# Storing the per-token query square sums to DRAM at the end of the chunk-preparation phase of the hybrid GDN and HGRN2 block

A Trainium2 kernel in Tile, reviewed for correctness before it was run.

## The reference

~~~python
import math
import jax
import jax.numpy as jnp
from jax import lax
import numpy as np
D_MODEL = 1024
BATCH = 1
SEQ = 2048
DEPTH = 1
CTX_LEN = 256
GRID_W = 64
A_HEADS = 4
A_DK = 128
A_DV = 128
A_CHUNK = 64
CONV_K = 5
B_HEADS = 4
B_DK = 128
B_DV = 128
B_CHUNK = 16
N_BRANCH = 2
A_QK = A_HEADS * A_DK
A_V = A_HEADS * A_DV
B_QK = B_HEADS * B_DK
B_V = B_HEADS * B_DV
CONV_DIM = 2 * A_QK + A_V
IN_SPLITS = (A_QK, A_QK, A_V, 2 * A_HEADS, 2 * A_HEADS, A_V,
             B_QK, B_QK, B_QK, B_V, B_V, N_BRANCH * D_MODEL)
D_IN = 2 * A_QK + 2 * A_V + 4 * A_HEADS + 3 * B_QK + 2 * B_V + N_BRANCH * D_MODEL
DEEPNORM_ALPHA = (2 * DEPTH) ** 0.25
DEEPNORM_BETA = (8 * DEPTH) ** -0.25
LN_EPS = 1e-6
RMS_EPS = 1e-6
L2_EPS = 1e-6
kernel_name = 'hybrid_gdn_hgrn2_dit_block'
def layer_norm(t):
    t = t.astype(jnp.float32)
    mu = jnp.mean(t, axis=-1, keepdims=True)
    var = jnp.mean(jnp.square(t - mu), axis=-1, keepdims=True)
    return (t - mu) * lax.rsqrt(var + LN_EPS)
def l2norm(t):
    return t * lax.rsqrt(jnp.sum(t * t, axis=-1, keepdims=True) + L2_EPS)
def rms_norm_gated(o, gain, gate):
    o = o * lax.rsqrt(jnp.mean(o * o, axis=-1, keepdims=True) + RMS_EPS) * gain
    return o.reshape(*o.shape[:-2], -1) * jax.nn.silu(gate)
def split_cols(z):
    out, start = [], 0
    for n in IN_SPLITS:
        out.append(z[..., start:start + n])
        start += n
    return out
def centred_dwconv(u, w):
    u = u.astype(jnp.float32)
    return lax.conv_general_dilated(
        u, w.astype(jnp.float32)[:, None, :], window_strides=(1,),
        padding=((CONV_K // 2, CONV_K // 2),),
        dimension_numbers=('NWC', 'WIO', 'NWC'), feature_group_count=u.shape[-1])
def to_colmajor(t, rows):
    bsz, rest = t.shape[0], t.shape[2:]
    return t.reshape(bsz, rows, GRID_W, *rest).swapaxes(1, 2).reshape(bsz, rows * GRID_W, *rest)
def from_colmajor(t, rows):
    bsz, rest = t.shape[0], t.shape[2:]
    return t.reshape(bsz, GRID_W, rows, *rest).swapaxes(1, 2).reshape(bsz, rows * GRID_W, *rest)
def _to_chunks(t, chunk):
    bsz, length, heads = t.shape[:3]
    t = t.reshape(bsz, length // chunk, chunk, heads, *t.shape[3:])
    return jnp.moveaxis(t, 3, 1)
def _from_chunks(o):
    n, bsz, heads, chunk, dv = o.shape
    return o.transpose(1, 0, 3, 2, 4).reshape(bsz, n * chunk, heads, dv)
def gdn_chunk_scan(q, k, v, g, beta, s0):
    dk = q.shape[-1]
    q, k, v = (_to_chunks(t, A_CHUNK) for t in (q, k, v))
    g, beta = _to_chunks(g, A_CHUNK), _to_chunks(beta, A_CHUNK)
    G = jnp.cumsum(g, axis=-1)
    idx = jnp.arange(A_CHUNK)
    incl = idx[:, None] >= idx[None, :]
    strict = idx[:, None] > idx[None, :]
    diff = G[..., :, None] - G[..., None, :]
    decay = jnp.where(incl, jnp.exp(jnp.where(incl, diff, 0.0)), 0.0)
    kb = k * beta[..., None]
    a_mat = jnp.where(strict, jnp.einsum('bhncd,bhnsd->bhncs', kb, k) * decay, 0.0)
    eye = jnp.eye(A_CHUNK, dtype=a_mat.dtype)
    rhs = jnp.concatenate([kb * jnp.exp(G)[..., None], v * beta[..., None]], axis=-1)
    sol = lax.linalg.triangular_solve(a_mat + eye, rhs, left_side=True, lower=True,
                                      unit_diagonal=True)
    w, u = sol[..., :dk], sol[..., dk:]
    attn = jnp.einsum('bhncd,bhnsd->bhncs', q, k) * decay
    qg = q * jnp.exp(G)[..., None]
    g_last = G[..., -1:]
    kd = k * jnp.exp(g_last - G)[..., None]
    xs = tuple(jnp.moveaxis(t, 2, 0) for t in (w, u, qg, attn, kd, jnp.exp(g_last[..., 0])))
    def step(S, inp):
        w_c, u_c, qg_c, attn_c, kd_c, gl_c = inp
        v_new = u_c - jnp.einsum('bhcd,bhdv->bhcv', w_c, S)
        o_c = jnp.einsum('bhcd,bhdv->bhcv', qg_c, S) + jnp.einsum('bhcs,bhsv->bhcv', attn_c, v_new)
        S = S * gl_c[..., None, None] + jnp.einsum('bhcd,bhcv->bhdv', kd_c, v_new)
        return S, o_c
    s_final, o = lax.scan(step, s0, xs)
    return _from_chunks(o), s_final
def gla_chunk_scan(q, k, v, g, s0):
    q, k, v, g = (_to_chunks(t, B_CHUNK) for t in (q, k, v, g))
    G = jnp.cumsum(g, axis=-2)
    idx = jnp.arange(B_CHUNK)
    incl = idx[:, None] >= idx[None, :]
    qg = q * jnp.exp(G)
    kg = k * jnp.exp(-G)
    attn = jnp.where(incl, jnp.einsum('bhncd,bhnsd->bhncs', qg, kg), 0.0)
    g_last = G[..., -1:, :]
    kd = k * jnp.exp(g_last - G)
    xs = tuple(jnp.moveaxis(t, 2, 0) for t in (qg, attn, v, kd, jnp.exp(g_last[..., 0, :])))
    def step(S, inp):
        qg_c, attn_c, v_c, kd_c, gl_c = inp
        o_c = jnp.einsum('bhcd,bhdv->bhcv', qg_c, S) + jnp.einsum('bhcs,bhsv->bhcv', attn_c, v_c)
        S = S * gl_c[..., :, None] + jnp.einsum('bhcd,bhcv->bhdv', kd_c, v_c)
        return S, o_c
    s_final, o = lax.scan(step, s0, xs)
    return _from_chunks(o), s_final
def prefix_scan(scan_fn, ctx_args, lat_args, s0, reverse):
    flip = (lambda t: jnp.flip(t, axis=1)) if reverse else (lambda t: t)
    o_ctx, s_ctx = scan_fn(*[flip(t) for t in ctx_args], s0)
    o_lat, _ = scan_fn(*[flip(t) for t in lat_args], s_ctx)
    return flip(o_ctx), flip(o_lat)
def project_stream(u, w_in_l, conv_w_l, a_log_l, dt_bias_l, lb_l):
    bsz, length, _ = u.shape
    (a_q, a_k, a_v, a_alpha, a_beta, a_gate,
     b_q, b_f_fwd, b_f_bwd, b_i, b_gate, merge) = split_cols(u @ w_in_l)
    qkv = jax.nn.silu(centred_dwconv(jnp.concatenate([a_q, a_k, a_v], axis=-1), conv_w_l))
    a_q = l2norm(qkv[..., :A_QK].reshape(bsz, length, A_HEADS, A_DK)) * A_DK ** -0.5
    a_k = l2norm(qkv[..., A_QK:2 * A_QK].reshape(bsz, length, A_HEADS, A_DK))
    a_v = qkv[..., 2 * A_QK:].reshape(bsz, length, A_HEADS, A_DV)
    a_g = -jnp.exp(a_log_l) * jax.nn.softplus(a_alpha.reshape(bsz, length, 2, A_HEADS) + dt_bias_l)
    a_b = jax.nn.sigmoid(a_beta.reshape(bsz, length, 2, A_HEADS))
    f_logit = jnp.stack([b_f_fwd, b_f_bwd], axis=2)
    f = lb_l + (1.0 - lb_l) * jax.nn.sigmoid(f_logit)
    b_g = jnp.log(f).reshape(bsz, length, 2, B_HEADS, B_DK)
    b_k = ((1.0 - lb_l) * jax.nn.sigmoid(-f_logit)).reshape(bsz, length, 2, B_HEADS, B_DK)
    b_q = jax.nn.silu(b_q).reshape(bsz, length, B_HEADS, B_DK) * B_DK ** -0.5
    b_i = b_i.reshape(bsz, length, B_HEADS, B_DV)
    return {'a_q': a_q, 'a_k': a_k, 'a_v': a_v, 'a_g': a_g, 'a_b': a_b, 'a_gate': a_gate,
            'b_q': b_q, 'b_k': b_k, 'b_g': b_g, 'b_i': b_i, 'b_gate': b_gate, 'merge': merge}
def merge_branches(o_a, o_b, p, a_norm_l, b_norm_l, w_a_out_l, w_b_out_l, w_out_l):
    y_a = rms_norm_gated(o_a, a_norm_l, p['a_gate']) @ w_a_out_l
    y_b = rms_norm_gated(o_b, b_norm_l, p['b_gate']) @ w_b_out_l
    gates = jax.nn.sigmoid(p['merge'].reshape(*p['merge'].shape[:-1], N_BRANCH, D_MODEL))
    return (gates[..., 0, :] * y_a + gates[..., 1, :] * y_b) @ w_out_l
def setup_inputs(seed: int = 0) -> dict:
    key = jax.random.key(seed)
    ks = jax.random.split(key, 20)
    f32 = jnp.float32
    def nrm(k, shape, scale):
        return jax.random.normal(k, shape, f32) * scale
    x = nrm(ks[0], (BATCH, SEQ, D_MODEL), 1.0)
    c = nrm(ks[1], (BATCH, D_MODEL), 1.0)
    ctx = nrm(ks[2], (BATCH, CTX_LEN, D_MODEL), 1.0)
    c_ctx = nrm(ks[3], (D_MODEL,), 1.0)
    w_mod = nrm(ks[4], (DEPTH, D_MODEL, 3 * D_MODEL), D_MODEL ** -0.5)
    b_mod = nrm(ks[5], (DEPTH, 3 * D_MODEL), 0.02)
    w_in = nrm(ks[6], (DEPTH, D_MODEL, D_IN), D_MODEL ** -0.5)
    conv_w = nrm(ks[7], (DEPTH, CONV_K, CONV_DIM), CONV_K ** -0.5)
    a_log = jnp.log(jax.random.uniform(ks[8], (DEPTH, 2, A_HEADS), f32, 1.0, 16.0))
    dt = jnp.exp(jax.random.uniform(ks[9], (DEPTH, 2, A_HEADS), f32, math.log(1e-3), math.log(1e-1)))
    dt_bias = dt + jnp.log(-jnp.expm1(-dt))
    lb_param = nrm(ks[10], (DEPTH + 1, 2, B_QK), 0.1)
    a_norm_g = 1.0 + nrm(ks[11], (DEPTH, A_DV), 0.02)
    b_norm_g = 1.0 + nrm(ks[12], (DEPTH, B_DV), 0.02)
    w_a_out = nrm(ks[13], (DEPTH, A_V, D_MODEL), DEEPNORM_BETA * A_V ** -0.5)
    w_b_out = nrm(ks[14], (DEPTH, B_V, D_MODEL), DEEPNORM_BETA * B_V ** -0.5)
    w_out = nrm(ks[15], (DEPTH, D_MODEL, D_MODEL), DEEPNORM_BETA * D_MODEL ** -0.5)
    ln_g = 1.0 + nrm(ks[16], (DEPTH, D_MODEL), 0.02)
    ln_b = nrm(ks[17], (DEPTH, D_MODEL), 0.02)
    return {'x': x, 'c': c, 'ctx': ctx, 'c_ctx': c_ctx, 'w_mod': w_mod, 'b_mod': b_mod,
            'w_in': w_in, 'conv_w': conv_w, 'a_log': a_log, 'dt_bias': dt_bias,
            'lb_param': lb_param, 'a_norm_g': a_norm_g, 'b_norm_g': b_norm_g,
            'w_a_out': w_a_out, 'w_b_out': w_b_out, 'w_out': w_out, 'ln_g': ln_g, 'ln_b': ln_b}
def reference(x, c, ctx, c_ctx, w_mod, b_mod, w_in, conv_w, a_log, dt_bias, lb_param,
              a_norm_g, b_norm_g, w_a_out, w_b_out, w_out, ln_g, ln_b):
    f32 = jnp.float32
    bsz = x.shape[0]
    rows = x.shape[1] // GRID_W
    lb_all = jnp.cumsum(jax.nn.softmax(lb_param.astype(f32), axis=0), axis=0)
    h_lat = x.astype(f32)
    h_ctx = ctx.astype(f32)
    s0_a = jnp.zeros((bsz, A_HEADS, A_DK, A_DV), f32)
    s0_b = jnp.zeros((bsz, B_HEADS, B_DK, B_DV), f32)
    cm = lambda t: to_colmajor(t, rows)
    for l in range(DEPTH):
        shift_l, scale_l, gate_l = jnp.split((jax.nn.silu(c) @ w_mod[l] + b_mod[l])[:, None, :], 3, axis=-1)
        shift_c, scale_c, gate_c = jnp.split(jax.nn.silu(c_ctx) @ w_mod[l] + b_mod[l], 3, axis=-1)
        u_lat = layer_norm(h_lat) * (1.0 + scale_l) + shift_l
        u_ctx = layer_norm(h_ctx) * (1.0 + scale_c) + shift_c
        pl = project_stream(u_lat, w_in[l], conv_w[l], a_log[l], dt_bias[l], lb_all[l])
        pc = project_stream(u_ctx, w_in[l], conv_w[l], a_log[l], dt_bias[l], lb_all[l])
        oa_ctx, oa_lat = 0.0, 0.0
        for d in range(2):
            o_c, o_l = prefix_scan(
                gdn_chunk_scan,
                (pc['a_q'], pc['a_k'], pc['a_v'], pc['a_g'][:, :, d], pc['a_b'][:, :, d]),
                (pl['a_q'], pl['a_k'], pl['a_v'], pl['a_g'][:, :, d], pl['a_b'][:, :, d]),
                s0_a, reverse=(d == 1))
            oa_ctx = oa_ctx + o_c
            oa_lat = oa_lat + o_l
        ob_ctx, ob_lat_cm = 0.0, 0.0
        for d in range(2):
            o_c, o_l = prefix_scan(
                gla_chunk_scan,
                (pc['b_q'], pc['b_k'][:, :, d], pc['b_i'], pc['b_g'][:, :, d]),
                (cm(pl['b_q']), cm(pl['b_k'][:, :, d]), cm(pl['b_i']), cm(pl['b_g'][:, :, d])),
                s0_b, reverse=(d == 1))
            ob_ctx = ob_ctx + o_c
            ob_lat_cm = ob_lat_cm + o_l
        ob_lat = from_colmajor(ob_lat_cm, rows)
        sub_lat = merge_branches(oa_lat, ob_lat, pl, a_norm_g[l], b_norm_g[l],
                                 w_a_out[l], w_b_out[l], w_out[l])
        if l < DEPTH - 1:
            sub_ctx = merge_branches(oa_ctx, ob_ctx, pc, a_norm_g[l], b_norm_g[l],
                                     w_a_out[l], w_b_out[l], w_out[l])
            h_ctx = layer_norm(DEEPNORM_ALPHA * h_ctx + gate_c * sub_ctx) * ln_g[l] + ln_b[l]
        h_lat = layer_norm(DEEPNORM_ALPHA * h_lat + gate_l * sub_lat) * ln_g[l] + ln_b[l]
    return h_lat.astype(x.dtype)
_first_inputs = setup_inputs
def setup_inputs(seed=0):
    import zlib
    import numpy as np
    out = dict(_first_inputs(seed))
    spreads = {}
    factors = {'ctx': 8.0,
     'c_ctx': 8.0,
     'b_mod': 8.0,
     'a_log': 3.944,
     'lb_param': 8.0,
     'a_norm_g': 8.0,
     'b_norm_g': 8.0,
     'ln_g': 2.861,
     'ln_b': 2.874}
    for name, (base, spread) in spreads.items():
        noise = np.random.default_rng([zlib.crc32(name.encode()), seed]).standard_normal(out[name].shape)
        drawn = base * np.exp(spread * noise) if base else spread * noise
        out[name] = jnp.asarray(drawn.astype(out[name].dtype))
    for name, factor in factors.items():
        out[name] = (out[name] * factor).astype(out[name].dtype)
    return out
_narrow_inputs = setup_inputs
def setup_inputs(seed=0):
    out = dict(_narrow_inputs(seed))
    wider = {'a_norm_g': 6.23, 'b_norm_g': 7.15, 'ln_g': 3.16, 'ln_b': 3.22}
    for name, times in wider.items():
        mean = out[name].mean()
        out[name] = (mean + times * (out[name] - mean)).astype(out[name].dtype)
    return out
_drawn_inputs = setup_inputs
def setup_inputs(seed=0):
    import zlib
    import numpy as np
    out = dict(_drawn_inputs(seed))
    spreads = {}
    factors = {}
    for name, (base, spread) in spreads.items():
        noise = np.random.default_rng([zlib.crc32(name.encode()), seed]).standard_normal(out[name].shape)
        drawn = base * np.exp(spread * noise) if base else spread * noise
        out[name] = jnp.asarray(drawn.astype(out[name].dtype))
    for name, factor in factors.items():
        out[name] = (out[name] * factor).astype(out[name].dtype)
    return out
~~~

## The kernel before

This version read memory that it had not written, or went out of bounds:

~~~text
RuntimeError: Attempt to read data for sbuf tensor sq_102 (id: 30) accessed memory that's partially uninitialized
~~~

Parts that the change does not touch are left out, as marked.

~~~python
from contextlib import ExitStack
import concourse.bass as bass
import concourse.tile as tile
from concourse import mybir
from concourse.masks import make_identity
from concourse._compat import with_exitstack
F32 = mybir.dt.float32
F32R = mybir.dt.float32r
U8 = mybir.dt.uint8
AF = mybir.ActivationFunctionType
ALU = mybir.AluOpType
PSUM = bass.MemoryType.PSUM
DRAM = bass.MemoryType.DRAM
P = 128
D = 1024
KB = D // P
SEQ = 2048
CTX = 256
TOK = SEQ + CTX
GW = 64
GR = SEQ // GW
H = 4
NC = TOK // P
NCC = CTX // P
GT = 512
NG = SEQ // GT
TAPS = 5
EPS = 1e-6
DN = 2.0 ** 0.25
QS = 128.0 ** -0.5
C_QKV, C_AB, C_GA = 0, 1536, 1552
C_BQ, C_FF, C_FB, C_BI, C_GB, C_MG = 2064, 2576, 3088, 3600, 4112, 4624
@with_exitstack
def block_kernel(ctx, tc, x, c, ctx_in, c_ctx, w_mod, b_mod, w_in, conv_w, a_log, dt_bias,
# ... lines 35 to 42 left out
    NEARLY = 3
    cp = ctx.enter_context(tc.tile_pool(name="cp", bufs=1))
    dr = ctx.enter_context(tc.tile_pool(name="dr", bufs=1, space=DRAM))
    ident = cp.tile([P, P], F32, name="ident")
    make_identity(nc, ident)
    onep = ExitStack()
    ones = onep.enter_context(tc.tile_pool(name="onep", bufs=1, side="right")).tile([P, P], F32, name="ones")
    po.memset(ones, 1.0)
    def mask(name, step, cm, base):
        t = cp.tile([P, P], F32R, name=name)
# ... lines 53 to 59 left out
    onesr = cp.tile([P, P], F32R, name="onesr")
    ve.tensor_copy(out=onesr, in_=ones)
    onep.close()
    stack2 = cp.tile([32, 16], F32, name="stack2")
    ve.tensor_copy(out=stack2, in_=ident[0:32, 0:16])
    ve.tensor_tensor(out=stack2, in0=stack2, in1=ident[0:32, 16:32], op=ALU.add)
    nhalf = cp.tile([P, 1], F32, name="nhalf")
    ve.memset(nhalf, -0.5)
    half = cp.tile([P, 1], F32, name="half")
    ve.memset(half, 0.5)
    NROW = 8 + 8 + 24 + 60 + 16 + 2
    R_C, R_CC, R_BM, R_CW, R_LB, R_GA, R_GB = 0, 8, 16, 40, 100, 116, 117
    cols = cp.tile([P, NROW], F32, name="cols")
    ab_bias = cp.tile([P, 2, 8], F32, name="ab_bias")
    shsc = cp.tile([P, 16, 2], F32, name="shsc")
    sc = cp.tile([P, KB, 2], F32, name="sc")
    lb_c = cp.tile([P, 8], F32, name="lb_c")
    lb_1 = cp.tile([P, 8], F32, name="lb_1")
    g_hi = cp.tile([P, 2, NC, H], F32R, name="g_hi")
    g_lo = cp.tile([P, 2, NC, H], F32R, name="g_lo")
    beta = cp.tile([P, 2, NC, H], F32, name="beta")
    eG = cp.tile([P, 2, NC, H], F32, name="eG")
    erem = cp.tile([P, 2, NC, H], F32, name="erem")
    gl = cp.tile([P, 2, NC, H], F32, name="gl")
    nbz = cp.tile([P, 2, NC, H], F32, name="nbz")
    nbze = cp.tile([P, 2, NC, H], F32, name="nbze")
    sq = cp.tile([P, NC, H], F32, name="sq")
    qkvD = dr.tile([NC, P, 3, H, P], F32, name="qkvD")
    knvD = dr.tile([NC, P, 2, H, P], F32, name="knvD")
    anD = dr.tile([NC, P, 2, H, P], F32, name="anD")
    dgD = dr.tile([NC, 2, H, 4, 32, 32], F32, name="dgD")
    nD = [dr.tile([NC, 2, H, 4, 32, 32], F32, name=f"nD{i}") for i in range(2)]
    atN = dr.tile([NC, P, 2, 2, H, P], F32, name="atN")
    sqD = dr.tile([NC, P, H], F32, name="sqD")
    oAD = dr.tile([SEQ, H * P], F32, name="oAD")
    qB = dr.tile([H, NG, P, GT], F32, name="qB")
    vB = dr.tile([H, NG + 1, P, 4, P], F32, name="vB")
    oP = dr.tile([H, NG, P, 4, P], F32, name="oP")
    oBD = dr.tile([SEQ // P, P, H, P], F32, name="oBD")
    gT = [dr.tile([P, SEQ], F32, name=f"gT{i}") for i in range(24)]
# ... lines 100 to 105 left out
    wpp = wp.enter_context(tc.tile_pool(name="wp", bufs=2))
    uhi, ulo = [None] * 5, [None] * 5
    for stk, gs, nm, kw in ((u23, (2, 3), "u23", {}), (u01, (0, 1), "u01", {}), (uC, (4,), "uC", {"side": "right"})):
        pl = stk.enter_context(tc.tile_pool(name=nm, bufs=1, **kw))
        for g in gs:
            n = GT if g < NG else CTX
            uhi[g] = pl.tile([P, KB, n], F32R, name=f"uhi{g}")
            ulo[g] = pl.tile([P, KB, n], F32R, name=f"ulo{g}")
    pj = psj.enter_context(tc.tile_pool(name="pj", bufs=3, space=PSUM))
    def load_w(c0):
        wh = wpp.tile([P, KB, P], F32R, tag="wh", name="wh")
        wl = wpp.tile([P, KB, P], F32R, tag="wl", name="wl")
        for j in range(0, KB, 4):
            ws = wpp.tile([P, 4, P], F32, tag="ws", name="ws", bufs=1)
# ... lines 120 to 123 left out
    def proj(w, gi):
        wh, wl = w
        n = GT if gi < NG else CTX
        ps = pj.tile([P, n], F32, tag="pj", name="ps")
# ... lines 128 to 133 left out
    def gate_block(i, groups, pool):
        w = load_w(gcol[i])
        for g in groups:
            ps = proj(w, g)
            t = pool.tile([P, GT], F32, tag="acc", name="gt", bufs=2)
# ... lines 139 to 143 left out
    with tc.tile_pool(name="w0", bufs=1, side="right") as w0, \
            tc.tile_pool(name="p0", bufs=4, space=PSUM) as p0:
        rows = w0.tile([NROW, P], F32, name="rows")
# ... lines 147 to 153 left out
        psr = p0.tile([P, NROW], F32, tag="m", name="psr")
# ... lines 155 to 159 left out
        pm = [p0.tile([2, 512], F32, tag="m", name=f"pm{j}") for j in range(4)]
        for k in range(KB):
            for j in range(2):
                wm = w0.tile([P, D], F32, tag="wm", name="wm", bufs=3)
# ... lines 164 to 167 left out
        pcol = p0.tile([P, 16, 2], F32, tag="m", name="pcol")
        for j in range(2):
            mr = w0.tile([2, D], F32, tag="wm", name="mr", bufs=3)
# ... lines 171 to 177 left out
        def norm_half(gi, hf):
            xs = []
            st = w0.tile([P, 2, 2, 6], F32, tag="st", name="st", bufs=2)
            mv = w0.tile([P, 2, 2], F32, tag="mv", name="mv", bufs=2)
            rs = w0.tile([P, 2], F32, tag="rs", name="rs", bufs=2)
            nm = w0.tile([P, 2], F32, tag="nm", name="nm", bufs=2)
            for t in range(2):
                xn = w0.tile([P, D], F32, tag="xn", name="xn", bufs=4)
# ... lines 186 to 202 left out
            for k in range(KB):
                pt = p0.tile([P, 256], F32, tag="m", name="pt")
                for t in range(2):
                    te.transpose(pt[:, t * P:t * P + P], xs[t][:, k * P:k * P + P], ident)
                u32 = w0.tile([P, 256], F32, tag="u32", name="u32", bufs=3)
# ... lines 208 to 218 left out
        mx = w0.tile([P, 8], F32, name="mx")
        e0 = w0.tile([P, 8], F32, name="e0")
        e1 = w0.tile([P, 8], F32, name="e1")
# ... lines 222 to 231 left out
    with tc.tile_pool(name="ra", bufs=2, side="right") as ra, \
            tc.tile_pool(name="pa", bufs=1, space=PSUM) as pa:
# ... lines 234 to 238 left out
        def conv(raw, n, o, blk, t0):
            acc = ra.tile([P, GT], F32, tag="acc", name="acc")
            sg = ra.tile([P, GT], F32, tag="sg", name="sg")
# ... lines 242 to 254 left out
        for blk in range(12):
            w = load_w(C_QKV + blk * P)
            raw = ra.tile([P, SEQ + 4], F32, tag="raw", name="raw")
# ... lines 258 to 261 left out
            if blk >= H:
                rawc = ra.tile([P, CTX + 4], F32, tag="rawc", name="rawc")
# ... lines 264 to 270 left out
        ws = wpp.tile([P, KB, 16], F32, tag="ws", name="wsa", bufs=1)
        sy.dma_start(out=ws, in_=w_in[0, :, C_AB:C_AB + 16].rearrange("(k p) n -> p k n", p=P))
        wa = wpp.tile([P, KB, 32], F32R, tag="wh", name="wa")
        ac.copy(out=wa[:, :, 0:16], in_=ws)
        po.tensor_tensor(out=wa[:, :, 16:32], in0=ws, in1=wa[:, :, 0:16].bitcast(F32), op=ALU.subtract)
        abT = ra.tile([P, SEQ + 4], F32, tag="raw", name="abT")
        abC = ra.tile([P, CTX + 4], F32, tag="rawc", name="abC")
        for g in range(NG + 1):
            n = GT if g < NG else CTX
            ps = pj.tile([P, n], F32, tag="pj", name="psab")
# ... lines 281 to 287 left out
        pab = pa.tile([P, NC, 16], F32, tag="s", name="pab")
        for ch in range(NC):
            src = abC[0:32, ch * P:ch * P + P] if ch < NCC else abT[0:32, (ch - NCC) * P:(ch - NCC) * P + P]
            te.matmul(out=pab[:, ch, :], lhsT=src, rhs=stack2, start=True, stop=True)
        z, e, s1, s2, q_, g_t = (ra.tile([P, 2, NC, H], F32, name=f"sm{i}", bufs=1) for i in range(6))
# ... lines 293 to 314 left out
        for masks, dst in (((m_le, m_ge), eG), ((m_gt, m_lt), erem), ((onesr, onesr), gl)):
            pe = pa.tile([P, 2, NC, H], F32, tag="e", name="pe")
# ... lines 317 to 320 left out
    with tc.tile_pool(name="rb", bufs=1, side="right") as rb, \
            tc.tile_pool(name="pb", bufs=1, space=PSUM) as pb:
        m32 = rb.tile([P, 256], F32, name="m32")
        po.memset(m32, 1.0)
        po.memset(m32.rearrange("p (b t) -> p b t", t=32)[:, :, 0:1], 0.0)
        mk = [rb.tile([P, 4, P], U8, name=f"mk{d}") for d in range(2)]
        atB = [rb.tile([P, 4, P], F32, name=f"atB{d}") for d in range(2)]
        pat = pb.tile([P, 4, P], F32, name="pat")
# ... lines 329 to 336 left out
        def scan_group(h, d, g, ps, S):
# ... lines 338 to 341 left out
            s = rb.tile([P, GT], F32, tag="s", name="s", bufs=2)[:, :n]
            sn = rb.tile([P, GT], F32, tag="sn", name="sn")[:, :n]
            X = rb.tile([P, GT], F32, tag="X", name="X", bufs=2)[:, :n]
            fz = rb.tile([P, 4, 16], F32, tag="fz", name="fz", bufs=2)[:, :k_]
# ... lines 346 to 380 left out
            v = rb.tile([P, 4, P], F32, tag="v", name="v")
            sy.dma_start(out=v[:, :k_], in_=vB[h, g, :, :k_])
            if lat:
                q = rb.tile([P, GT], F32, tag="q", name="q")
# ... lines 385 to 392 left out
            if lat or d == 1:
                ag = rb.tile([P, 4, P], F32, tag="ag", name="ag")[:, :k_]
                ve.tensor_tensor(out=b4(ag), in0=b4(a), in1=fb(f0, 4), op=ALU.mult)
            if lat or d == 0:
                bg = rb.tile([P, 4, P], F32, tag="bg", name="bg")[:, :k_]
                po.tensor_tensor(out=b4(bg), in0=b4(b), in1=fb(f1, 4), op=ALU.mult)
            kx = bg if d == 0 else ag
            pk = pb.tile([P, 4, P], F32, tag="tr", name="pk", bufs=2)[:, :k_]
            for i in range(k_):
                te.transpose(pk[:, i, :], kx[:, i, :], ident)
            kd = rb.tile([P, 4, P], F32, tag="kd", name="kd")[:, :k_]
            ac.copy(out=kd, in_=pk)
            pS = pb.tile([P, 4, P], F32, tag="S", name="pS")[:, :k_]
            for i in range(k_):
                te.matmul(out=pS[:, i, :], lhsT=kd[:, i, :], rhs=v[:, i, :], start=True, stop=True)
            if lat:
                a64 = rb.tile([P, 4, 64], F32, tag="a64", name="a64")
                b64 = rb.tile([P, 4, 64], F32, tag="b64", name="b64")
                b32 = rb.tile([P, 4, 64], F32, tag="b32", name="b32")
# ... lines 412 to 427 left out
                o = rb.tile([P, 4, P], F32, tag="o", name="o")
                if d == 1:
                    sy.dma_start(out=o, in_=oP[h, g])
                pw = pb.tile([P, 4, P], F32, tag="o", name="pw")
                qg = ag if d == 0 else bg
            for i in (range(k_) if d == 0 else range(k_ - 1, -1, -1)):
# ... lines 434 to 436 left out
                S2 = rb.tile([P, P], F32, tag="S", name="S2", bufs=6)
# ... lines 438 to 441 left out
                S = S2
# ... lines 443 to 449 left out
        for h in range(H):
            w = load_w(C_BI + h * P)
            for g in (4, 0, 1, 2, 3):
                n = GT if g < NG else CTX
                ps = proj(w, g)
                iv = rb.tile([P, GT], F32, tag="s", name="iv", bufs=2)
                ac.copy(out=iv[:, :n], in_=ps)
                pt = pb.tile([P, GT], F32, tag="tr", name="pt", bufs=2)
                for t in range(n // P):
                    te.transpose(pt[:, t * P:t * P + P], iv[:, t * P:t * P + P], ident)
                iv2 = rb.tile([P, GT], F32, tag="X", name="iv2", bufs=2)
# ... lines 461 to 463 left out
            for g in range(NG):
                ps = proj(w, g)
                qt = rb.tile([P, GT], F32, tag="s", name="qt", bufs=2)
                ac.activation(out=qt, in_=ps, func=AF.Sigmoid)
                ve.scalar_tensor_tensor(out=qt, in0=qt, scalar=QS, in1=ps, op0=ALU.mult, op1=ALU.mult)
                sy.dma_start(out=qB[h, g], in_=qt)
            for d in range(2):
                w = load_w((C_FF, C_FB)[d] + h * P)
                S = None
                for g in ((4, 0, 1, 2, 3), (4, 3, 2, 1, 0))[d]:
                    S = scan_group(h, d, g, proj(w, g), S)
    uC.close()
    if 'qkv' in dbg:
        sy.dma_start(out=dbg['qkv'][2:], in_=qkvD[2:])
        sy.dma_start(out=dbg['qkv'][0:2, :, 0:3:2], in_=qkvD[0:2, :, 0:3:2])
        sy.dma_start(out=dbg['oB'], in_=oBD)
        return
    with tc.tile_pool(name="rc", bufs=2, side="right") as rc, \
            tc.tile_pool(name="pc", bufs=1, space=PSUM) as pc:
        CG = 6
        Nb = rc.tile([P, 2, H, P], F32, name="Nb", bufs=1)
        N64 = rc.tile([P, H, 64], F32, name="N64", bufs=1)
        po.memset(Nb, 0.0)
        po.memset(N64, 0.0)
        junk = rc.tile([P, P], mybir.dt.bfloat16, name="junk", bufs=1)
        def bl(a):
            return slice(32 * a, 32 * a + 32)
        def prep(ch):
            lat = ch >= NCC
            l = rc.tile([P, 3, H, P], F32, tag="l", name="l", bufs=1)
            if lat:
                sy.dma_start(out=l, in_=qkvD[ch])
            else:
                sy.dma_start(out=l[:, 0:3:2], in_=qkvD[ch, :, 0:3:2])
            kT, qT, vT = l[:, 0], l[:, 1], l[:, 2]
            kv = rc.tile([P, 2, H, P], F32, tag="kv", name="kv", bufs=1)
            sk = rc.tile([P, H], F32, tag="sk", name="sk")
            nk = rc.tile([P, H], F32, tag="nk", name="nk")
            pt = pc.tile([P, H, P], F32, tag="t", name="pk", bufs=2)
            for h in range(H):
                te.transpose(pt[:, h, :], kT[:, h, :], ident)
            for h in range(H):
                ac.activation(out=junk, in_=pt[:, h, :], func=AF.Square, accum_out=sk[:, h:h + 1])
            ac.copy(out=kv[:, 0], in_=pt)
            if lat:
                pq = pc.tile([P, H, P], F32, tag="t", name="pq", bufs=2)
                for h in range(H):
                    te.transpose(pq[:, h, :], qT[:, h, :], ident)
                for h in range(H):
                    ac.activation(out=junk, in_=pq[:, h, :], func=AF.Square, accum_out=sq[:, ch, h:h + 1])
            ve.tensor_scalar(out=sk, in0=sk, scalar1=EPS, scalar2=None, op0=ALU.add)
            po.tensor_tensor(out=nk, in0=sk, in1=half.to_broadcast([P, H]), op=ALU.pow)
            ve.reciprocal(out=sk, in_=sk)
            ve.scalar_tensor_tensor(out=nbz[:, :, ch, :], in0=beta[:, :, ch, :], scalar=-1.0,
                                    in1=sk.unsqueeze(1).to_broadcast([P, 2, H]), op0=ALU.mult, op1=ALU.mult)
            ve.tensor_tensor(out=nbze[:, :, ch, :], in0=nbz[:, :, ch, :], in1=erem[:, :, ch, :], op=ALU.mult)
            pv = pc.tile([P, H, P], F32, tag="t", name="pv", bufs=2)
            for h in range(H):
                te.transpose(pv[:, h, :], vT[:, h, :], ident)
            ve.tensor_tensor(out=kv[:, 1], in0=pv, in1=nk.unsqueeze(2).to_broadcast([P, H, P]), op=ALU.mult)
            sy.dma_start(out=knvD[ch], in_=kv)
            pkk = pc.tile([P, H, P], F32, tag="kk", name="pkk")
            for h in range(H):
                te.matmul(out=pkk[:, h, :], lhsT=kT[:, h, :], rhs=kT[:, h, :], start=True, stop=True)
            if lat:
                pkq = pc.tile([P, H, P], F32, tag="kq", name="pkq")
                for h in range(H):
                    te.matmul(out=pkq[:, h, :], lhsT=kT[:, h, :], rhs=qT[:, h, :], start=True, stop=True)
            an = rc.tile([P, 2, H, P], F32, tag="an", name="an", bufs=1)
            dg = rc.tile([P, 2, H, 32], F32, tag="n3", name="dg")
            for d in range(2):
                mr = (m_le, m_ge)[d]
                ml = (m_gt, m_lt)[d]
                ps = pc.tile([P, H, P], F32, tag="t", name="pseg", bufs=2)
                for i, g_ in enumerate((g_hi, g_lo)):
                    gm = rc.tile([P, H, P], F32R, tag="gm", name="gm")
                    po.tensor_tensor(out=gm, in0=mr.bitcast(F32).unsqueeze(1).to_broadcast([P, H, P]),
                                     in1=g_[:, d, ch, :].bitcast(F32).unsqueeze(2).to_broadcast([P, H, P]), op=ALU.mult)
                    te.matmul(out=ps, lhsT=ml, rhs=gm, start=(i == 0), stop=(i == 1))
                dec = rc.tile([P, H, P], F32, tag="dec", name="dec")
                ac.activation(out=dec, in_=ps, func=AF.Exp)
                sgn = 1 if d == 0 else -1
                po.affine_select(out=dec, in_=dec, pattern=[[0, H], [sgn, P]], compare_op=ALU.is_ge, fill=0.0,
                                 base=0, channel_multiplier=-sgn)
                for h in range(H):
                    ve.scalar_tensor_tensor(out=an[:, d, h, :], in0=pkk[:, h, :], scalar=nbz[:, d, ch, h:h + 1],
                                            in1=dec[:, h, :], op0=ALU.mult, op1=ALU.mult)
                if lat:
                    ve.tensor_tensor(out=dec, in0=pkq, in1=dec, op=ALU.mult)
                    sy.dma_start(out=atN[ch, :, d, 0], in_=dec)
            sy.dma_start(out=anD[ch], in_=an)
            for b in range(4):
                ac.copy(out=dg[bl(b)], in_=an[bl(b), :, :, bl(b)])
            sy.dma_start(out=dgD[ch].rearrange("d h b i j -> (b i) (d h) j"), in_=dg.rearrange("p d h j -> p (d h) j"))
        def solve(d, c0):
            NP = 16 * CG
            A = rc.tile([NP, 32, 32], F32, tag="sA", name="sA", bufs=1)
            XT = rc.tile([NP, 32, 32], F32, tag="sX", name="sX", bufs=1)
            T = rc.tile([NP, 32 * 32], F32, tag="sT", name="sT", bufs=1)
            def view(t):
                return t[c0:c0 + CG, d].rearrange("c h b i j -> c (h b) (i j)")
            def pview(t):
                return t.rearrange("p i j -> p (i j)")
            sy.dma_start(out=pview(A), in_=view(dgD))
            po.memset(XT, 0.0)
            po.memset(XT.rearrange("p a b -> p (a b)")[:, 0:1024:33], 1.0)
            for n in range(1, 32):
                i = n if d == 1 else 31 - n
                lo, hi = (0, i) if d == 1 else (i + 1, 32)
                t3 = T[:, 0:n * n].rearrange("p (c j) -> p c j", j=n)
                ve.tensor_tensor(out=t3, in0=A[:, i:i + 1, lo:hi].to_broadcast([NP, n, n]), in1=XT[:, lo:hi, lo:hi], op=ALU.mult)
                ve.tensor_reduce(out=XT[:, lo:hi, i], in_=t3, axis=mybir.AxisListType.X, op=ALU.add)
            T3 = T.rearrange("p (a b) -> p a b", b=32)
            ac.copy(out=T3, in_=XT.rearrange("p a b -> p b a"))
            sy.dma_start(out=view(nD[0]), in_=pview(T3))
            sy.dma_start(out=view(nD[1]), in_=pview(XT))
        def levels(ch):
            an = rc.tile([P, 2, H, P], F32, tag="an2", name="an2", bufs=1)
            sy.dma_start(out=an, in_=anD[ch])
            n3 = rc.tile([P, 2, H, 32], F32, tag="n3", name="n3")
            nt = rc.tile([P, 2, H, 32], F32, tag="nt", name="nt")
            for t, i in ((n3, 0), (nt, 1)):
                sy.dma_start(out=t.rearrange("p d h j -> p (d h) j"), in_=nD[i][ch].rearrange("d h b i j -> (b i) (d h) j"))
            for b in range(4):
                po.tensor_copy(out=Nb[bl(b), :, :, bl(b)], in_=n3[bl(b)])
                d = b // 2
                ac.copy(out=N64[bl(b), :, bl(b % 2)], in_=nt[bl(b), d])
            pairs = [(d, 2 * p + d, 2 * p + 1 - d) for d in range(2) for p in range(2)]
            py = pc.tile([P, H, 64], F32, tag="lv", name="py")
            for d, s, t in pairs:
                for h in range(H):
                    te.matmul(out=py[bl(t), h, 0:32], lhsT=an[bl(s), d, h, bl(t)], rhs=nt[bl(s), d, h, :], start=True, stop=True)
            yt = rc.tile([P, H, 64], F32, tag="yt", name="yt", bufs=1)
            ve.tensor_copy(out=yt[:, :, 0:32], in_=py[:, :, 0:32])
            pn = pc.tile([P, H, 32], F32, tag="lv", name="pn")
            pt = pc.tile([P, H, 32], F32, tag="t", name="pnt", bufs=2)
            for d, s, t in pairs:
                for h in range(H):
                    te.matmul(out=pn[bl(s), h, :], lhsT=yt[bl(t), h, 0:32], rhs=n3[bl(t), d, h, :], start=True, stop=True)
                    if s // 2 == d:
                        te.matmul(out=pt[bl(t), h, :], lhsT=n3[bl(t), d, h, :], rhs=yt[bl(t), h, 0:32], start=True, stop=True)
            for d, s, t in pairs:
                ac.copy(out=Nb[bl(s), d, :, bl(t)], in_=pn[bl(s)])
                if s // 2 == d:
                    ve.tensor_copy(out=N64[bl(t), :, bl(s % 2)], in_=pt[bl(t)])
            hs = [(d, slice(64 * d, 64 * d + 64), slice(64 - 64 * d, 128 - 64 * d)) for d in range(2)]
            py = pc.tile([P, H, 64], F32, tag="lv", name="py2")
            for d, s, t in hs:
                for h in range(H):
                    te.matmul(out=py[t, h, :], lhsT=an[s, d, h, t], rhs=N64[s, h, :], start=True, stop=True)
            yt = rc.tile([P, H, 64], F32, tag="yt", name="yt2", bufs=1)
            ve.tensor_copy(out=yt, in_=py)
            pn = pc.tile([P, H, 64], F32, tag="lv", name="pn2")
            for d, s, t in hs:
                for h in range(H):
                    te.matmul(out=pn[s, h, :], lhsT=yt[t, h, :], rhs=Nb[t, d, h, t], start=True, stop=True)
            for d, s, t in hs:
                ac.copy(out=Nb[s, d, :, t], in_=pn[s])
            sy.dma_start(out=atN[ch, :, :, 1], in_=Nb)
        for c0 in range(0, NC, CG):
            for ch in range(c0, c0 + CG):
                prep(ch)
            for d in range(2):
                solve(d, c0)
            for ch in range(c0, c0 + CG):
                levels(ch)
        sy.dma_start(out=sqD.rearrange("c p h -> p c h"), in_=sq)
        for i in range(NEARLY, 24):
            gate_block(i, (0, 1), rc)
    u01.close()
    with tc.tile_pool(name="re", bufs=2, side="right") as re:
        with tc.tile_pool(name="rd", bufs=2, side="right") as rd, \
                tc.tile_pool(name="pd", bufs=5, space=PSUM) as pd:
            SA = []
            for d in range(2):
                t = rd.tile([P, H, P], F32, tag=f"S{d}", name=f"S{d}")
                po.memset(t, 0.0)
                SA.append(t)
            def hp(ap):
                return ap.rearrange("p (h e) -> p h e", h=H)
            def stepA(d, ch, lat, second, last):
                kq = rd.tile([P, 2, H, P], F32, tag="kq", name="kq")
                kv = rd.tile([P, 2, H, P], F32, tag="kv", name="kv")
                an = rd.tile([P, 2, H, P], F32, tag="an", name="an")
                i0 = 0 if lat else 1
                sy.dma_start(out=kq[:, 0:2 - i0], in_=qkvD[ch, :, 0:2 - i0])
                sy.dma_start(out=kv, in_=knvD[ch])
                sy.dma_start(out=an[:, i0:2], in_=atN[ch, :, d, i0:2])
                S = SA[d]
                t0 = (ch - NCC) * P
                if second:
                    part = rd.tile([P, H, P], F32, tag="pa", name="part")
                    sy.dma_start(out=part, in_=hp(oAD[t0:t0 + P]))
                kT, qT, kn, vn, at, N = kq[:, 0], kq[:, 1], kv[:, 0], kv[:, 1], an[:, 0], an[:, 1]
                def mm4(lhs, rhs):
                    ps = pd.tile([P, H, P], F32, tag="A", name="psA")
                    for h in range(H):
                        te.matmul(out=ps[:, h, :], lhsT=lhs[:, h, :], rhs=rhs[:, h, :], start=True, stop=True)
                    return ps
                def tok_scale(tag, ps, sc_):
                    t = rd.tile([P, H, P], F32, tag=tag, name=tag)
                    for h in range(H):
                        ac.activation(out=t[:, h, :], in_=ps[:, h, :], func=AF.Copy, scale=sc_[:, d, ch, h:h + 1])
                    return t
                pk = mm4(kT, S)
                r = rd.tile([P, H, P], F32, tag="r", name="r")
                for h in range(H):
                    ve.scalar_tensor_tensor(out=r[:, h, :], in0=pk[:, h, :], scalar=eG[:, d, ch, h:h + 1], in1=vn[:, h, :],
                                            op0=ALU.mult, op1=ALU.subtract)
                pv = mm4(N, r)
                if not last:
                    pS = mm4(kn, tok_scale("vx", pv, nbze))
                    S2 = rd.tile([P, H, P], F32, tag=f"S{d}", name="S2")
                    for h in range(H):
                        ve.scalar_tensor_tensor(out=S2[:, h, :], in0=S[:, h, :], scalar=gl[:, d, ch, h:h + 1], in1=pS[:, h, :],
                                                op0=ALU.mult, op1=ALU.add)
                    SA[d] = S2
                if lat:
                    vv = tok_scale("vv", pv, nbz)
                    o = tok_scale("o", mm4(qT, S), eG)
                    pw = mm4(at, vv)
                    if second:
                        po.tensor_tensor(out=o, in0=o, in1=part, op=ALU.add)
                    ve.tensor_tensor(out=o, in0=o, in1=pw, op=ALU.add)
                    sy.dma_start(out=hp(oAD[t0:t0 + P]), in_=o)
            order = [list(range(NC)), list(range(NCC - 1, -1, -1)) + list(range(NC - 1, NCC - 1, -1))]
            seen = set()
            for s in range(NC):
                for d in range(2):
                    ch = order[d][s]
                    stepA(d, ch, ch >= NCC, ch >= NCC and ch in seen, s == NC - 1)
                    seen.add(ch)
        for i in range(24):
            gate_block(i, (2, 3), re)
    psj.close()
    u23.close()
    wp.close()
    if 'oA' in dbg:
        sy.dma_start(out=dbg['oA'], in_=oAD)
        return
    with tc.tile_pool(name="wo", bufs=1) as wo:
        wab = [[wo.tile([P, H, D], F32R, name=f"wab{i}{j}") for j in range(2)] for i in range(2)]
        wout = [wo.tile([P, KB, D], F32R, name=f"wout{j}") for j in range(2)]
        sqt = wo.tile([P, SEQ // P, H], F32, name="sqt")
        sqv = sqD[NCC:NC].rearrange("c p h -> (c p) h").rearrange("(r cg q) h -> q r cg h", cg=SEQ // P, q=4)
        for q in range(4):
            sy.dma_start(out=sqt[32 * q:32 * q + 32], in_=sqv[q])
        ve.tensor_scalar(out=sqt, in0=sqt, scalar1=EPS, scalar2=EPS * 128.0, op0=ALU.add, op1=ALU.mult)
        with tc.tile_pool(name="wq", bufs=2, side="right") as wq, tc.tile_pool(name="pg", bufs=2, space=PSUM) as pgp:
            gate_row = wq.tile([P, D], F32, name="gate_row", bufs=1)
            sy.dma_start(out=gate_row, in_=b_mod[0, 2 * D:3 * D].partition_broadcast(P))
            for j in range(2):
                pg = pgp.tile([P, 512], F32, tag="pg", name="pg")
                wm = wq.tile([P, KB, 512], F32, tag="wm", name="wm2", bufs=1)
                sy.dma_start(out=wm, in_=w_mod[0, :, 2 * D + j * 512:2 * D + j * 512 + 512].rearrange("(k p) n -> p k n", p=P))
                for k in range(KB):
                    te.matmul(out=pg, lhsT=sc[:, k, 0:1].to_broadcast([P, P]), rhs=wm[:, k, :], start=(k == 0), stop=(k == KB - 1))
                gr = gate_row[:, j * 512:j * 512 + 512]
                ve.tensor_tensor(out=gr, in0=pg, in1=gr, op=ALU.add)
            for i, (w_, hi, lo, n) in enumerate(((w_a_out, *wab[0], H), (w_b_out, *wab[1], H), (w_out, *wout, KB))):
                for k in range(n):
                    ws = wq.tile([P, D], F32, tag="ws", name="ws2")
                    sy.dma_start(out=ws, in_=w_[0, k * P:k * P + P, :])
                    if i == 2:
                        ve.tensor_tensor(out=ws, in0=ws, in1=gate_row, op=ALU.mult)
                    ac.copy(out=hi[:, k, :], in_=ws)
                    po.tensor_tensor(out=lo[:, k, :], in0=ws, in1=hi[:, k, :].bitcast(F32), op=ALU.subtract)
        with tc.tile_pool(name="ww", bufs=2, side="right") as ww, tc.tile_pool(name="pw", bufs=2, space=PSUM) as pw_:
            lng = ww.tile([P, D], F32, name="lng", bufs=1)
            lnb = ww.tile([P, D], F32, name="lnb", bufs=1)
            sy.dma_start(out=lng, in_=ln_g[0].partition_broadcast(P))
            sy.dma_start(out=lnb, in_=ln_b[0].partition_broadcast(P))
            oA_cm = oAD.rearrange("(r c) e -> c r e", c=GW)
            out_cm = out[0].rearrange("(r c) d -> c r d", c=GW)
            TG = 256
            for tg in range(SEQ // TG):
                on = []
                for t in range(2):
                    cc = 2 * tg + t
                    o2 = ww.tile([P, 2, H, P], F32, tag="o2", name="o2")
                    sy.dma_start(out=o2[:, 0].rearrange("p h e -> p (h e)"), in_=oA_cm[4 * cc:4 * cc + 4])
                    sy.dma_start(out=o2[:, 1], in_=oBD[cc])
                    ms = ww.tile([P, 2, H], F32, tag="ms", name="ms")
                    jk = ww.tile([P, P], mybir.dt.bfloat16, tag="jk", name="jk", bufs=1)
                    for i in range(2):
                        for h in range(H):
                            ac.activation(out=jk, in_=o2[:, i, h, :], func=AF.Square, scale=128.0 ** -0.5,
                                          accum_out=ms[:, i, h:h + 1])
                    ve.tensor_tensor(out=ms[:, 0], in0=ms[:, 0], in1=sqt[:, cc], op=ALU.add)
                    ve.tensor_scalar(out=ms[:, 1], in0=ms[:, 1], scalar1=EPS, scalar2=None, op0=ALU.add)
                    po.tensor_tensor(out=ms, in0=ms, in1=nhalf.unsqueeze(1).to_broadcast([P, 2, H]), op=ALU.pow)
                    o2f = o2.rearrange("p i h e -> p (i h) e")
                    ve.tensor_tensor(out=o2f, in0=o2f, in1=ms.rearrange("p i h -> p (i h)").unsqueeze(2).to_broadcast([P, 8, P]),
                                     op=ALU.mult)
                    on.append(o2)
                yh = ww.tile([P, 8, TG], F32R, tag="yh", name="yh", bufs=1)
                yl = ww.tile([P, 8, TG], F32R, tag="yl", name="yl", bufs=1)
                for k in range(8):
                    i, h = divmod(k, H)
                    gt = ww.tile([P, TG], F32, tag="g", name="gt", bufs=3)
                    sy.dma_start(out=gt, in_=gT[k][:, tg * TG:tg * TG + TG])
                    sg = ww.tile([P, TG], F32, tag="sg", name="sgt")
                    ac.activation(out=sg, in_=gt, func=AF.Sigmoid)
                    ve.scalar_tensor_tensor(out=gt, in0=gt, scalar=cols[:, R_GA + i:R_GA + i + 1], in1=sg,
                                            op0=ALU.mult, op1=ALU.mult)
                    pt = pw_.tile([P, TG], F32, tag="t", name="ptw")
                    for t in range(2):
                        te.transpose(pt[:, t * P:t * P + P], on[t][:, i, h, :], ident)
                    ve.tensor_tensor(out=gt, in0=pt, in1=gt, op=ALU.mult)
                    ac.copy(out=yh[:, k, :], in_=gt)
                    po.tensor_tensor(out=yl[:, k, :], in0=gt, in1=yh[:, k, :].bitcast(F32), op=ALU.subtract)
                mh = ww.tile([P, KB, TG], F32R, tag="mh", name="mh", bufs=1)
                ml = ww.tile([P, KB, TG], F32R, tag="ml", name="ml", bufs=1)
                for m in range(KB):
                    mg = ww.tile([P, 2, TG], F32, tag="mg", name="mg", bufs=2)
                    for i in range(2):
                        sy.dma_start(out=mg[:, i, :], in_=gT[8 + 8 * i + m][:, tg * TG:tg * TG + TG])
                    ac.activation(out=mg, in_=mg, func=AF.Sigmoid)
                    py = pw_.tile([P, 2, TG], F32, tag="y", name="py")
                    ms_ = slice(m * P, m * P + P)
                    for i in range(2):
                        wh, wl = wab[i]
                        for k in range(H):
                            te.matmul(out=py[:, i, :], lhsT=wh[:, k, ms_], rhs=yh[:, H * i + k, :], start=(k == 0), stop=False)
                            te.matmul(out=py[:, i, :], lhsT=wh[:, k, ms_], rhs=yl[:, H * i + k, :], start=False, stop=False)
                            te.matmul(out=py[:, i, :], lhsT=wl[:, k, ms_], rhs=yh[:, H * i + k, :], start=False, stop=(k == H - 1))
                    ve.tensor_tensor(out=mg, in0=py, in1=mg, op=ALU.mult)
                    ve.tensor_tensor(out=mg[:, 0], in0=mg[:, 0], in1=mg[:, 1], op=ALU.add)
                    ac.copy(out=mh[:, m, :], in_=mg[:, 0])
                    po.tensor_tensor(out=ml[:, m, :], in0=mg[:, 0], in1=mh[:, m, :].bitcast(F32), op=ALU.subtract)
                for t in range(2):
                    cc = 2 * tg + t
                    xt = ww.tile([P, D], F32, tag="x", name="xt")
                    sy.dma_start(out=xt, in_=x_cm[4 * cc:4 * cc + 4])
                    ts_ = slice(t * P, t * P + P)
                    for n in range(2):
                        ps = pw_.tile([P, 512], F32, tag="o", name="pso", bufs=3)
# ... lines 801 to 806 left out
                    st = ww.tile([P, 2, 6], F32, tag="st", name="st2")
                    mv = ww.tile([P, 2], F32, tag="mv", name="mv2")
                    rs_ = ww.tile([P, 1], F32, tag="rs", name="rs2")
# ... lines 810 to 818 left out
_INS = ['x', 'c', 'ctx', 'c_ctx', 'w_mod', 'b_mod', 'w_in', 'conv_w', 'a_log', 'dt_bias', 'lb_param',
        'a_norm_g', 'b_norm_g', 'w_a_out', 'w_b_out', 'w_out', 'ln_g', 'ln_b']
_OUTS = [((1, 2048, 1024), 'float32')]
def kernel(**inputs):
# ... lines 823 to 829 left out
    for name in _INS:
        a = _np.ascontiguousarray(inputs[name])
        arrays[f"in_{name}_dram"] = a
        args.append(nc.dram_tensor(f"in_{name}_dram", a.shape, _mybir.dt.from_np(a.dtype), kind="ExternalInput").ap())
    for i, (shape, dtype) in enumerate(_OUTS):
        dt = _mybir.dt.from_np(_np.dtype(dtype))
        args.append(nc.dram_tensor(f"out_{i}_dram", shape, dt, kind="ExternalOutput").ap())
# ... lines 837 to 842 left out
~~~

## The change

The kernel leaves the GDN queries unnormalised and accounts for their norm later, inside the epsilon of the gated RMS norm. The preparation phase therefore collects each query's square sum in `sq`, and one DMA stores these sums to `sqD`, from which the output phase reloads them in column-major token order. Context chunks need no query and compute none, so the store now covers only the latent chunks, from `NCC` on, in both source and destination.

~~~diff
--- before.py
+++ after.py
@@ -626,9 +626,9 @@
             for d in range(2):
                 solve(d, c0)
             for ch in range(c0, c0 + CG):
                 levels(ch)
-        sy.dma_start(out=sqD.rearrange("c p h -> p c h"), in_=sq)
+        sy.dma_start(out=sqD[NCC:].rearrange("c p h -> p c h"), in_=sq[:, NCC:])
         for i in range(NEARLY, 24):
             gate_block(i, (0, 1), rc)
     u01.close()
     with tc.tile_pool(name="re", bufs=2, side="right") as re:
~~~

## The check

The check is the build for the chip, then a run in the instruction-level simulator with its race detector on. The run must end, and the outputs must be finite and agree with the reference within bounds. The ways it can end:

A. it passes
B. a data race: two accesses to the same memory (SBUF, PSUM or DRAM) that nothing orders, a PSUM bank conflict among them
C. a semaphore race: a wait that different increments can meet, or an increment or clear that is not ordered with a wait and can change what the wait sees
D. deadlock or hang: instructions wait on each other for ever, whether the build finds the cycle, the simulator stops, or the run times out
E. NaN or inf turns up in an output or on the way
F. wrong values: finite, but they differ from the reference by more than the check allows
G. a read of memory that was never written or still holds another tile's data, or an access out of bounds
H. the build refuses the kernel: no space, an operand or instruction that the hardware rules do not allow, or a check of the builder such as low-precision accumulation
I. the chip stops the program with an error

## The review, before the run

The build and the run up to the `sq` store are indirect evidence. The earlier version built, and it simulated as far as a DMA that needs every latent `prep`. Slot counts, pool sides and operand rules are the same apart from one smaller DMA.

**The changed DMA.**
- `sq` is `[P, NC, H]` with NC = 18 and NCC = 2. Its only writer is `accum_out=sq[:, ch, h:h + 1]` under `if lat`, where `lat = ch >= NCC`.
- The loops over `c0` in 0, 6, 12 with CG = 6 visit chunks 0 to 17, so chunks 2 to 17 and all four heads are written on 128 partitions. `sq[:, NCC:]` is exactly that set.
- The destination `sqD[NCC:]` is `[16, P, H]`, viewed as `[P, 16, H]`, and the shapes match.
- Tile orders the ScalarE writes before the DMA.

**The reader of `sqD`.**
- `sqv` starts from `sqD[NCC:NC]`, so the two unwritten chunks are never read.
- The split `(r cg q)` is 32 × 16 × 4 = 2048. Token (row r, column 4·cg + q) lands at partition 32q + r, slot cg.
- `oA_cm[4 * cc:4 * cc + 4]` gives the same partition order, so `sqt[:, cc]` lines up with `ms[:, 0]`.

**Other context holes of the same kind.**
- `prep` loads `l[:, 0:3:2]` for context chunks and uses `qT` only under `if lat`.
- `atN[ch, :, d, 0]` is stored only for latent chunks. `stepA` sets `i0 = 1` for context and loads only `an[:, 1:2]` and `kq[:, 0:1]`. `mm4(qT, S)` and `mm4(at, vv)` are under `if lat`. These are closed.
- `nbz`, `nbze`, `knvD` and `anD` are written for every chunk.

**Solve and levels.**
- `XT` is fully set. `T` is read whole only after the copy fills `T3`.
- The pairs in `levels` write all four quadrants of `py` and `pn`. `pnt` is written and read only in quadrants 1 and 2.
- `Nb` and `N64` start at zero, and the same blocks are rewritten for each chunk.

**Phase D.**
- Forward visits chunk s. Backward visits 1, 0, then 17 down to 2. They cross at chunks 9 and 10, and `ch in seen` marks the later visit, so `part` reads rows already stored.
- `last` holds only at step 17, where both chunks are latent.
- PSUM use is 5 `A` banks plus 3 `pj` banks, which makes 8.

**Output phase.**
- PSUM use is 2 + 2 + 3 = 7 banks. In `py`, group 0 finishes before group 1's `start=True`. By the Trainium skill's page on PSUM, that flag clears written bits but not data, so sharing the bank is safe.
- `on` holds two `o2` tiles under `bufs=2`, which suffices.
- `gT` groups 2 and 3 are written for all 24 blocks, and groups 0 and 1 for blocks 3 to 23. Blocks 0 to 2 of groups 0 and 1 must come from left-out lines.

**Algebra and numerics.**
- With unnormalised k, `pv` is (I − K·diag(nbz))⁻¹ r, then scaled by `nbz` or `nbze`. This matches the reference after `v` is multiplied by `nk`.
- `dec` keeps the diagonal, but the solve uses strictly triangular entries and `at` needs the diagonal.
- Decays come from sums over p < k ≤ j, so large negative `g` underflows to zero and no exponent overflows.
- The epsilon term `(sq + EPS) * EPS * 128` equals RMS_EPS divided by the squared query scale.
- The chunk of 128 instead of 64 is exact mathematics, with fp32 or hi/lo products.

**Least trust.** The code after the old failure point deserves the least trust, phase D's scan and the output phase with its left-out residual and layer-norm lines, and so do the unseen early `gate_block` calls. The GLA scan's factors are also out of sight, though the failed run got past them without a complaint. No visible line there is wrong.

Chances: A 0.69, B 0.05, C 0.01, D 0.03, E 0.03, F 0.11, G 0.06, H 0.01, I 0.01.

Forecast: A

## The result

The version passed the check.

## Why

**The store.** The earlier run stopped on a read of `sq_102` that was partly uninitialized. The store in that version read all of `sq`, which is `[P, NC, H]` with NC = (2048 + 256) / 128 = 18, so 72 columns per partition.

- The only visible writer is `accum_out=sq[:, ch, h:h + 1]` under `if lat:`, with `lat = ch >= NCC` and NCC = 2. Chunks 0 and 1, eight columns, were never written.
- The change reads `sq[:, NCC:]`, which is chunks 2 to 17. The group loop, with `c0` at 0, 6 and 12 and `CG = 6`, calls `prep` for all of them, and all four heads are written.
- Tile derives the order from the ScalarE writes to the DMA.

**The other side of the store.** `sqD[NCC:]` holds chunks 2 to 17 as well, so both views are `[128, 16, 4]`. Chunks 0 and 1 of `sqD` stay unwritten. That is harmless only because the reload starts from `sqD[NCC:NC]`.

Three small slips would have broken it:

- Slicing the source alone would pair 16 chunks with 18.
- Storing to `sqD[:NC - NCC]` would shift every sum by two chunks and leave chunks 16 and 17, which the reload reads, unwritten.
- Starting the reload at chunk 0 with the same 16 chunks, `sqD[:NC - NCC]`, would read unwritten DRAM.

**Neighbouring holes.** Other data also exists only for latent chunks, and each reader listed here leaves it out for context.

- `prep` loads `l[:, 0:3:2]`, which are planes 0 and 2, and touches `qT` only under `if lat`.
- `stepA` sets `i0 = 0 if lat else 1`. Context then loads `kq[:, 0:1]` and `an[:, 1:2]`, and the products with `qT` and `at` sit under `if lat:`. Loading both planes of `atN` for context would have read unwritten DRAM one phase later, a fault of the old kind, since `atN[ch, :, d, 0]` is stored for latent chunks only.

**The second visit.** Forward takes chunk s. Backward takes 1, 0, then chunk 19 − s. At step 9 they are at chunks 9 and 10, and at step 10 they exchange them. `ch in seen` therefore makes `part` read rows of `oAD` that the other direction has already stored. Tile orders that load after the store, because `oAD` is a tile. A wrong flag on the first visit would have read unwritten DRAM.

**Token order.** `(r cg q)` puts latent token (row r, column 4·cg + q) at partition 32q + r, the same order as `oA_cm[4 * cc:4 * cc + 4]`. A swap of `cg` and `q` would have given finite but wrong epsilon terms.

**What the evidence does not settle.** The two runs differ in one line, so the pair pins the cause of the old stop and its cure. The pass covers the left-out lines only as a whole. It shows, for example, that `gT` blocks 0 to 2 of groups 0 and 1 are written somewhere, since the output phase reads them. The margin to the error bound is not shown, and neither are other input draws. A version with `sq` cleared instead of sliced was not run.

## On a chip

No chip run is shown, so the values on silicon stay open. The Trainium skill's "ScalarE: Activation LUTs" page reports measured hardware `exp` errors of up to 165 ULP for inputs in [1, 2), and this kernel takes its decays from `AF.Exp`; whether the simulator reproduces those errors is not shown.

## The review in hindsight

The forecast was right. The deciding step was the comparison of sets: the chunks written under `if lat`, the chunks the new store reads, and the chunks `sqv` reloads are all 2 to 17. The review then looked for other data missing on the context side and closed `l`, `kq`, `atN` and `an` by their slices, which is one place where a second fault of the same kind could have been.

One support was weaker than it was made to sound. The review says of the GLA scan's factors that "the failed run got past them without a complaint". The earlier stop was an uninitialized-read check at one DMA. It gives no verdict on the values the scan had produced. Tile may also reorder ready work, so the position of the store in the code does not prove that every earlier line had run. Of the two runs, only the final pass checks the scan's values against the reference.

## What to carry to other kernels

When a run stops on a partly unwritten buffer and the cure is to shrink the access, write down three sets: what is written under its condition, what the access now covers, and what later readers take. The access must stay inside what is written, and what later readers take must stay inside what the access stored, with matching offsets on both sides of the DMA. Then look for every other buffer filled under the same condition and check that its readers skip the same part, because the first stop hides any later one.
